# A change to a kernel

A Trainium2 kernel in raw Bass. Each change is traced through the code before it is run; then its result is given, and at the end why.

## The inputs

From the reference program:

~~~python
D_MODEL = 1024
BATCH = 1
SEQ = 512
DEPTH = 1
D_MIX = D_MODEL
ATT_WIDTH = D_MIX // 2
POOL_WIDTH = D_MIX - ATT_WIDTH
HEAD_DIM = 64
N_HEADS = ATT_WIDTH // HEAD_DIM
IDX_HEADS = 4
IDX_DIM = 64
IDX_ROPE_DIM = 32
INDEX_TOPK = 256
POOL_WINDOWS = (2, 4, 8, 16)
N_POOL_GROUPS = len(POOL_WINDOWS)
POOL_CH = POOL_WIDTH // N_POOL_GROUPS
D_FF = 2816
ROPE_THETA = 10000.0
NORM_EPS = 1e-6
Q_BLOCK = 128
IN_SPLITS = (ATT_WIDTH, ATT_WIDTH, ATT_WIDTH, IDX_HEADS * IDX_DIM, IDX_DIM, IDX_HEADS, POOL_WIDTH)
IN_COLS = sum(IN_SPLITS)
GRID_W = 64
CTX_LEN = 256
A_HEADS = 8
A_KV_HEADS = 2
A_GROUPS = A_HEADS // A_KV_HEADS
B_HEADS = 8
B_KV_HEADS = 2
B_GROUPS = B_HEADS // B_KV_HEADS
WINDOW = 128
BLOCK = 128
CONV_WIDTH = 3
LN_EPS = 1e-5
QK_EPS = 1e-6
N_MOD = 6
DEEPNORM_ALPHA = (2.0 * DEPTH) ** 0.25
DEEPNORM_BETA = (8.0 * DEPTH) ** -0.25
OFF_QA = 0
OFF_KA = OFF_QA + A_HEADS * HEAD_DIM
OFF_VA = OFF_KA + A_KV_HEADS * HEAD_DIM
OFF_QB = OFF_VA + A_KV_HEADS * HEAD_DIM
def setup_inputs(seed=0):
    out = dict(first_inputs(seed))
    for name, value in second_inputs(seed + 1).items():
        if name != "x":
            out[name + "_2"] = value
    return out
def setup_inputs(seed=0):
    import zlib
    import numpy as np
    out = dict(_drawn_inputs(seed))
    spreads = {}
    factors = {'ffn1_norm': 4.541,
     'mix_norm': 3.858,
     'q_norm': 8.0,
     'k_norm': 8.0,
     'ffn2_norm': 7.579,
     'ctx_2': 8.0,
     'c_ctx_2': 4.854,
     'b_mod_2': 6.121,
     'b_in_2': 8.0,
     'attn_sink_2': 8.0,
     'q_norm_g_2': 8.0,
     'k_norm_g_2': 8.0,
     'w_branch_a_2': 2.715,
     'w_branch_b_2': 3.194,
     'ln1_b_2': 2.873,
     'conv_b_2': 8.0,
     'ln2_b_2': 2.851}
    for name, (base, spread) in spreads.items():
        noise = np.random.default_rng([zlib.crc32(name.encode()), seed]).standard_normal(out[name].shape)
        drawn = base * np.exp(spread * noise) if base else spread * noise
        out[name] = jnp.asarray(drawn.astype(out[name].dtype))
    for name, factor in factors.items():
        out[name] = (out[name] * factor).astype(out[name].dtype)
    return out
~~~

## The kernel

This version passes the check below. Parts that the changes do not touch are left out, as marked.

~~~python
from contextlib import ExitStack
import numpy as np
import concourse.bass as bass
from concourse import mybir
F32 = mybir.dt.float32
F32R = mybir.dt.float32r
I32 = mybir.dt.int32
ALU = mybir.AluOpType
ACT = mybir.ActivationFunctionType
AX_X = mybir.AxisListType.X
P = 128
D = 1024
S = 512
# ... lines 14 to 20 left out
DH = 64
NH = 8
ATT = NH * DH
NKV = 2
# ... lines 25 to 40 left out
SLAB = 8 * P
# ... lines 42 to 62 left out
    before = np.where(col >= row, np.float32(0), neg)
    after = np.where(col <= row, np.float32(0), neg)
# ... lines 65 to 111 left out
def _build(nc, t, stack):
# ... lines 113 to 121 left out
    def ffn(name, gate, up, up_off, down):
        for n, (f0, nf) in enumerate(PARTS_OF[name]):
            stage(f"{name}_up{n}", 2 * nf, SLAB, lambda i, j, f0=f0: [
# ... lines 125 to 128 left out
    def columns(name, w, first, n):
        stage(name, n, SLAB, lambda i, j: [(0, kview(w)[:, :, bass.ds((i * 4 + j) * P + first, P)])])
# ... lines 131 to 135 left out
    stage("ctxkv", 4, SLAB, lambda i, j: [(0, kview(w_in2)[:, 4 * (j % 2):4 * (j % 2) + 4,
# ... lines 137 to 151 left out
    stage("merge", KT, SLAB, lambda i, j: [
# ... lines 153 to 170 left out
    def at(name, where, cols, dt=F32):
        room, first = where
        base, size = first_byte[room]
        assert (first + cols) * 4 <= size, (name, room)
        return nc.alloc_sbuf_tensor_at(name, [P, cols], dt, offset=base + first * 4)
# ... lines 176 to 180 left out
    region("stats", 3 * S)
    actH = at("actH", ("act", 0), KT * S, F32R)
    actL = at("actL", ("act", KT * S), KT * S, F32R)
    hidH = at("hidH", ("hid", 0), KT * S, F32R)
    hidL = at("hidL", ("hid", KT * S), KT * S, F32R)
    region("raw", SLOTS * SLAB)
    raw = at("raw", ("raw", 0), SLOTS * SLAB)
    region("high", SLOTS * SLAB)
    wH = at("wH", ("high", 0), SLOTS * SLAB, F32R)
    region("low", SLOTS * SLAB)
    wL = at("wL", ("low", 0), SLOTS * SLAB, F32R)
    region("const", N_CONST)
    const = at("const", ("const", 0), N_CONST)
    cols = sb("cols", 4 * P)
    ones = sb("ones", P)
    gain0 = sb("gain0", KT)
    zero = sb("zero", 1)
    rB = at("rB", ("stats", 0), S)
    acc = at("acc", ("stats", S), S)
    sq = at("sq", ("stats", 2 * S), S)
    rn = sb("rn", ST)
    small = sb("small", 4 * 64)
    modc = sb("modc", 48)
    modx = sb("modx", 16)
    silu_c = sb("silu_c", 16)
    gain1 = sb("gain1", 2 * DH)
    gain2 = sb("gain2", 2 * DH)
    region("rope", 4 * ST * DH + 512)
    ropeT = at("ropeT", ("rope", 0), 4 * ST * DH)
    biasx = at("biasx", ("rope", 4 * ST * DH), 512)
    sink = sb("sink", 2 * NH)
    kHA = at("kHA", ("kv", 0), NKV * (CTX + S), F32R)
    kHB = at("kHB", ("kv", 1536), NKV * (CTX + S), F32R)
    kLA = at("kLA", ("free", 8320 - NKV * (CTX + S)), NKV * (CTX + S), F32R)
    kLB = at("kLB", ("rope", 0), NKV * (CTX + S), F32R)
    vA = at("vA", ("kv", 3072), (CT + ST) * NKV * DH)
    vB = at("vB", ("kv", 3840), (CT + ST) * NKV * DH)
    pool_head = sb("pool_head", 16)
    inv_w = sb("inv_w", len(POOL_WINDOWS))
    k_scale = sb("k_scale", ST * NH)
    ssq = sb("ssq", 64)
    stat = sb("stat", 4 * 32)
    ln_col = sb("ln_col", 2 * KT)
    ln_mean = sb("ln_mean", 4 * ST)
    ln_out = sb("ln_out", 2 * KT)
    exp_of_zero = sb("exp_of_zero", 1)
    def cv(name):
        a, w = CONST[name]
        return const[:, a:a + w]
    ident = cv("ident")
    def col(name, n):
        g, first, _ = VEC[name]
        return cols[:, bass.ds(n + (g * P + first), 1)]
    g1 = at("g1", ("free", 0), S)
    sg = at("sg", ("free", S), S)
    ur = at("ur", ("free", 2 * S), S)
    h = at("h", ("free", 3 * S), S)
    xnat = at("xnat", ("hid", 0), ST * D)
    vec_rows = at("vec_rows", ("hid", ST * D), 4 * P)
    mod_raw = at("mod_raw", ("free", 4 * S), 4096)
    mod_acc = at("mod_acc", ("free", 4 * S + 4096), 1024)
    hcH = [at("hcH0", ("kv", 4 * S), 4 * CTX, F32R), at("hcH1", ("free", 12 * S + 9 * P), 4 * CTX, F32R)]
    hcL = [at("hcL0", ("hid", 6 * S), 4 * CTX, F32R), at("hcL1", ("hid", 14 * S), 4 * CTX, F32R)]
    ctx_nat = at("ctx_nat", ("kv", 0), CT * D)
    tA = at("tA", ("free", 0), S)
    tB = at("tB", ("free", S), S)
    u_pool = at("u_pool", ("free", 2 * S), 4 * S)
    work = at("work", ("free", 6 * S), 9 * P)
    v1 = at("v1", ("free", 6 * S + 9 * P), ST * ATT)
    pool_w = at("pool_w", ("free", 10 * S + 9 * P), 4 * P)
    kctx = at("kctx", ("kv", 0), 4 * P)
    rel = at("rel", ("free", 12 * S + 9 * P), 2 * S)
    qiT = at("qiT", ("hid", 0), 4 * S)
    kiT = at("kiT", ("hid", 4 * S), S)
    rel_room = [at(f"rel_i{n}", ("hid", n * S), S) for n in (5, 6, 7, 11, 12, 13, 14, 15)]
    pi = at("pi", ("hid", KT * S), ST * IDX_COLS)
    q1 = at("q1", ("hid", 0), ST * ATT)
    k1 = at("k1", ("hid", KT * S), ST * ATT)
    qT1 = at("qT1", ("kv", 4 * P), NH * P)
    kT1 = at("kT1", ("act", 0), 4 * S)
    attn1 = at("attn1", ("free", 2 * S), ST * ATT)
# ... lines 262 to 267 stand in the diff
    total2A = [at(f"total2A{n}", ("free", (ST + n) * S), S) for n in range(4)]
    total2B = [at(f"total2B{n}", ("kv", (n + 1) * S), S) for n in range(2)]
    total2B += [at(f"total2B{n + 2}", ("const", CONST["causal"][0] + n * S), S) for n in range(2)]
    shifted_q = [at(f"shifted_q{n}", ("stats", n * S), S, F32R) for n in range(3)]
    shifted_q += [at("shifted_q3", ("free", ST * 1536), S, F32R)]
    qB0 = at("qB0", ("raw", 3 * SLAB), NH * P, F32R)
    qA1 = at("qA1", ("raw", 2 * SLAB), NH * P, F32R)
    qB1 = at("qB1", ("raw", 0), NH * P, F32R)
    identR = at("identR", ("const", CONST["causal"][0]), P, F32R)
    maskR = at("maskR", ("const", CONST["sin2"][0]), 2 * P, F32R)
    neg_max = sb("neg_max", 20, F32R)
    unit = sb("unit", DH)
    nat = at("nat", ("free", 0), ST * 1536)
    bias2 = at("bias2", ("free", ST * 1536), 1536)
    tC = at("tC", ("free", ST * 1536 + 1536), 640)
    gates = at("gates", ("hid", 0), 16 * S)
    qA = at("qA", ("act", 0), NH * S, F32R)
    qB = at("qB", ("act", NH * S), NH * S, F32R)
    qA0 = at("qA0", ("const", CONST["cos1"][0]), NH * P, F32R)
    attnT = at("attnT", ("free", 0), 8 * S)
    attnL = at("attnL", ("free", 0), 8 * S, F32R)
    mA = at("mA", ("free", 2 * ST * ATT), S)
    mB = at("mB", ("free", 2 * ST * ATT + S), S)
    cg = at("cg", ("free", 0), 2 * S)
    cu = at("cu", ("free", 2 * S), 2 * S)
    h3 = at("h3", ("free", 6 * S), S)
    sq2 = at("sq2", ("free", 4 * S), 2 * S)
    dev = at("dev", ("free", 10 * S), 2 * S)
    early = at("early", ("free", 7 * S), S)
    ln2_gB = at("ln2_gB", ("kv", 0), D)
    ln2_bB = at("ln2_bB", ("kv", D), D)
    out_nat = at("out_nat", ("free", 8 * S), ST * D)
    aff = at("aff", ("free", 8 * S), 2 * HS)
    ps = stack.enter_context(nc.psum_tensor("ps", [P, 8, 512], F32))
    def sem(name):
        return stack.enter_context(nc.semaphore(name))
    x_in = [sem(f"x_in{n}") for n in range(2 * ST)]
    first_in = sem("first_in")
    vec_in, const_in, misc_in, ctx_in, bias_in = sem("vec_in"), sem("const_in"), sem("misc_in"), sem("ctx_in"), sem("bias_in")
    tables_in = sem("tables_in")
    late_gate = sem("late_gate")
    table_ready = sem("table_ready")
    v_late, v_block = sem("v_late"), sem("v_block")
    raw_in = [sem(f"raw_in{j}") for j in range(SLOTS)]
    mod_in = [sem(f"mod_in{q}") for q in range(2)]
    cleared = sem("cleared")
    hi_ready = sem("hi_ready")
    lo_ready = sem("lo_ready")
    slab_done = sem("slab_done")
    drained_v, drained_a = sem("drained_v"), sem("drained_a")
    v_step, a_step, p_step = sem("v_step"), sem("a_step"), sem("p_step")
    vec_T, cols_ready = sem("vec_T"), sem("cols_ready")
    gain_in, gain_T, gain_ready = sem("gain_in"), sem("gain_T"), sem("gain_ready")
    xT = sem("xT")
    act_hi = sem("act_hi")
    act_ready = sem("act_ready")
    hid_ready = sem("hid_ready")
    sq_ready = sem("sq_ready")
    acc_done = sem("acc_done")
    row_sum, rn_ready, row_bcast = sem("row_sum"), sem("rn_ready"), sem("row_bcast")
    stat_out = sem("stat_out")
    silu_ready = sem("silu_ready")
    h_ready, h_high = sem("h_ready"), sem("h_high")
    silu_c_ready = sem("silu_c_ready")
    mod_half, mod_sum, mod_cols = sem("mod_half"), sem("mod_sum"), sem("mod_cols")
    ctx_T, ctx_drained, hc_ready = sem("ctx_T"), sem("ctx_drained"), sem("hc_ready")
    kctx_ready = sem("kctx_ready")
    idx_rot, idx_T, idx_cols, idx_keys, idx_qk, idx_rel, idx_rel_used = (sem(n) for n in (
        "idx_rot", "idx_T", "idx_cols", "idx_keys", "idx_qk", "idx_rel", "idx_rel_used"))
    qi_zero = sem("qi_zero")
    scored = sem("scored")
    pooled, pool_mm, pool_hi, pool_lo = sem("pooled"), sem("pool_mm"), sem("pool_hi"), sem("pool_lo")
    k_scaled, k_rot = sem("k_scaled"), sem("k_rot")
    q_scaled, q_rot = sem("q_scaled"), sem("q_rot")
    exp_begun = sem("exp_begun")
    qk_sq, qk_rot, qk_T, qk_out = sem("qk_sq"), sem("qk_rot"), sem("qk_T"), sem("qk_out")
    att_qk, q2_rot, q2_T, q2_hi, q2_lo, k2_hi = (sem(n) for n in ("att_qk", "q2_rot", "q2_T", "q2_hi", "q2_lo", "k2_hi"))
    logit, probs, prob_T, probT_a, probT_v, pv, attn_out = (sem(n) for n in (
        "logit", "probs", "prob_T", "probT_a", "probT_v", "pv", "attn_out"))
    lg_done, lg_max, shift_ready, shift_T, shift_row = (sem(n) for n in (
        "lg_done", "lg_max", "shift_ready", "shift_T", "shift_row"))
    q_copied, sink_diag, tables2 = sem("q_copied"), sem("sink_diag"), sem("tables2")
    turned_qk, prob_ready, step_pv, added_p, added_v = (sem(n) for n in (
        "turned_qk", "prob_ready", "step_pv", "added_p", "added_v"))
# ... lines 352 to 381 left out
    def wide(T):
        return T >= ST
    def key_blocks(T):
        near = [b for b in range(T + 1, T + 4) if CT <= b < CT + ST]
        return list(range(CT + ST)) if wide(T) else near + list(range(CT))
    def mask_block(T, s):
        b = key_blocks(T)[s]
        return None if wide(T) or b not in (T + 1, T + 3) or b < CT else (T + 1, T + 3).index(b)
    STEPS2 = [(T, s) for T in range(TILES2) for s in range(len(key_blocks(T)))]
    STEP_OF = {ts: i for i, ts in enumerate(STEPS2)}
# ... lines 392 to 394 left out
    def room_of(n):
        T, head = divmod(n, NH)
        context, band = head // 4 * (CTX + S), cv("band")
        near, odd = context + CTX + (T - 1) * P, n % 2
        if wide(T):
# ... lines 400 to 409 left out
    def four(T):
        return slice(0, 5) if wide(T) else slice(DH, DH + 5)
# ... lines 412 to 480 left out
    flat = ps[:].rearrange("p b n -> p (b n)")
    def prob2(T, s, kv):
        ring, first = (prob2B, STEP_OF[ST, 0]) if wide(T) else (prob2A, 0)
        return ring[(STEP_OF[T, s] - first) % 4 * 2 + kv]
    def total2(T, kv):
        return (total2B if wide(T) else total2A)[T % 2 * 2 + kv]
# ... lines 487 to 489 left out
    def queries(T, kv):
        if T in QUERY_HOME:
            return four_heads(QUERY_HOME[T][:, kv * S:(kv + 1) * S])
        q = (qB if wide(T) else qA)[:].rearrange("p (m s) -> p m s", m=NH)
# ... lines 494 to 497 left out
    def added_to(T, s, kv):
        adds = [(t, e, v) for t, e in STEPS2 for v in range(NKV) if added_by_pool(t, e)]
        return adds.index((T, s, kv)) + 1
    def added_by_pool(T, s):
        return 0 < s < last_step(T) if wide(T) else True
# ... lines 503 to 508 left out
    def turned(n, branch):
# ... lines 510 to 515 left out
        high, low = ((b[:].rearrange("p (v s) -> p v s", v=NKV)) for b in ((kHA, kHB)[branch], (kLA, kLB)[branch]))
        if what == "c":
            return src, high[own, :, 0:CTX], low[own, :, 0:CTX], high[other, :, 0:CTX]
        src = ps[own, TURN_BANK[n], :]
        return src, high[own, h, CTX:], low[own, h, CTX:], high[other, h, CTX:]
# ... lines 521 to 532 left out
        for to, frm in ((0, half), (half, 0)):
# ... lines 534 to 558 left out
    def _(sp):
# ... lines 560 to 567 left out
        def slab(st, i, j, first=False):
            if not first:
                sp.wait_ge(lo_ready, (i * 4 + (st["base"] + j - 3)) * 2)
            if st["name"] == "merge" and isinstance(i, int) and i == 0 and j >= 2:
                sp.wait_ge(total_done, ST)
                if j == 3:
                    sp.wait_ge(turned_qk, 2 * STEP_OF[ST, last_step(ST)] + 2)
            if st["name"] == "merge" and i == 1 and j == 0:
                sp.wait_ge(turned_qk, 2 * STEP_OF[ST + 1, last_step(ST + 1)] + 2)
            for c, src, *rows in st["sources"](i, j):
                k, n = src.shape[1], src.shape[2]
                dst = raw[rows[0] if rows else slice(0, P), j * SLAB + c * P:j * SLAB + c * P + k * n].rearrange(
# ... lines 580 to 621 left out
    def _(pool):
# ... lines 623 to 629 left out
        def lows(st, i, then=None, slots=range(SLOTS), halves=(0, 1)):
            for j in slots:
                a, w = j * SLAB, st["width"]
# ... lines 633 to 685 left out
        def add_probs(T, e, kv):
            if not added_by_pool(T, e):
                return
            total, first = total2(T, kv), 1 if wide(T) else 0
            pool.wait_ge(prob_ready, 2 * STEP_OF[T, e] + kv + 1)
            if e > first:
                pool.wait_ge(added_p, added_to(T, e - 1, kv))
            elif not wide(T):
# ... lines 694 to 696 left out
            before = prob2(T, 0, kv) if wide(T) and e == first else total
            G.tensor_tensor(total[:], before[:], prob2(T, e, kv)[:], ALU.add).then_inc(added_p, 1)
# ... lines 699 to 702 left out
        for st in stages:
# ... lines 704 to 722 left out
            else:
# ... lines 724 to 735 left out
                if st["name"] == "merge":
# ... lines 737 to 741 left out
                    for kv in range(NKV):
                        sink_added(0, kv)
                    for T, e in STEPS2:
# ... lines 745 to 748 left out
                        for kv in range(NKV):
# ... lines 750 to 778 left out
    def _(pe):
# ... lines 780 to 795 left out
        def feature_tiles(name, opH, opL, ready, K=KT, drained=drained_v, after=None, late=None, peel=0, during=None, tail=None,
                          first=None, paired=False):
            st = stage_of[name]
            def body(i, js=range(SLOTS)):
                for j in js:
                    pe.wait_ge(drained, i * 4 + (drain_base[name] + j - 3))
                    for k in range(K):
# ... lines 803 to 806 left out
                        a = j * SLAB + k * P
# ... lines 808 to 831 left out
        def slab_pair(name, ready, K, after=None):
            st, d0 = stage_of[name], drain_base[name]
            for ks in (range(K - 1), (K - 1,)):
                for j in range(2):
                    for k in ks:
# ... lines 837 to 841 left out
                        a = j * SLAB + k * P
# ... lines 843 to 848 left out
        def token_tiles(name, width, bank0, before, after=None, tiles=None, inside=None, bank_free=None):
            st = stage_of[name]
            before()
            for j in range(SLOTS):
                for kk in range(2):
                    k, a = 2 * j + kk, j * SLAB + kk * width
# ... lines 855 to 901 left out
        def first_slabs():
# ... lines 903 to 919 left out
            for j in range(1, SLOTS):
                pe.wait_ge(drained_v, 4 + [X_BANK[m] for m in X_LAST].index(j) + 1)
                for k in range(KT):
                    if k in (0, KT // 2):
                        pe.wait_ge(lo_ready, j * 2 + (1 if k == 0 else 2))
                    a = j * SLAB + k * P
# ... lines 926 to 940 left out
        def token_halves(name, ready, K, seen, early, hook):
            st, d0 = stage_of[name], drain_base[name]
            slab_pair(name, ready, K)
            for j in range(2, SLOTS):
                pe.wait_ge(lo_ready, (st["base"] + j + 1) * 2)
                pe.wait_ge(drained_v, d0 + j - 3)
                for k in range(K):
                    a = j * SLAB + k * P
# ... lines 949 to 952 left out
            for half in range(2):
                for j in range(SLOTS):
# ... lines 955 to 959 left out
                    for k in range(K):
                        a = j * SLAB + k * P
# ... lines 962 to 989 left out
        def third_slabs():
            st, d0 = stage_of["f3_up0"], drain_base["f3_up0"]
            for half in range(2):
                for js in ((0, 1, 2), (3,)):
                    for k in range(KT):
                        for j in js:
# ... lines 996 to 1002 left out
                            a = j * SLAB + k * P
# ... lines 1004 to 1070 left out
        for j in range(SLOTS):
            pe.wait_ge(lo_ready, (st["base"] + j + 1) * 2)
            for kk in range(4):
                if (j, kk) == (2, 2):
                    row_sums(1)
                k, a = 4 * (j % 2) + kk, j * SLAB + kk * 256
# ... lines 1077 to 1112 left out
        for j in range(SLOTS):
            pe.wait_ge(lo_ready, (st["base"] + j + 1) * 2)
            pe.wait_ge(drained_v, drain_base["ctxkv"] + j + 1)
            for k in range(KT):
                a = j * SLAB + k * P
# ... lines 1118 to 1226 left out
        def logits2(n):
# ... lines 1228 to 1243 left out
            for key, w in pieces:
                out = flat[:, at_col:at_col + w]
                if wide(T):
# ... lines 1247 to 1252 left out
        def shift_rows(T, kv):
# ... lines 1254 to 1262 left out
            nc.tensor.transpose(flat[0:5, shift_col(T, kv):][:, 0:P], maxima_of(T, kv).bitcast(F32), ident).then_inc(shift_T, 1)
        def turned_logits(T, e, kv):
            i, a = STEP_OF[T, e], kv * (CTX + S) + key_blocks(T)[e] * P
            kH, kL, rows = (kHB, kLB, slice(0, P)) if wide(T) else (kHA, kLA, slice(0, DH + 5))
# ... lines 1267 to 1270 left out
            else:
                pe.wait_ge(prob_ready, 2 * i - 1 + kv)
# ... lines 1273 to 1282 left out
            mm.then_inc(turned_qk, 1)
        def step_values(T, e):
            v, b = (vB if wide(T) else vA), key_blocks(T)[e]
            pe.wait_ge(prob_ready, 2 * STEP_OF[T, e] + 2)
# ... lines 1287 to 1290 left out
            for kv, half in enumerate((lower, upper)):
                mm = product(ps[half, 7, :], v[:, b * NKV * DH + kv * DH:][:, 0:DH], prob2(T, e, kv)[:],
                             e == 0, e == last_step(T))
            mm.then_inc(step_pv, 1)
        def totals_spread(T):
            if wide(T):
                pe.wait_ge(added_v, 2 * (T - ST) + 2)
            else:
                pe.wait_ge(added_p, added_to(T, last_step(T), 1))
# ... lines 1300 to 1306 left out
        def second_attention():
            for T, e in STEPS2:
# ... lines 1309 to 1333 left out
                if (T, e) == STEPS2[-1]:
# ... lines 1335 to 1337 left out
        def out1_part(j, ks):
            for k in ks:
                if j == 0 and k < 4:
                    pe.wait_ge(hid_ready, NF + 4 + k + 1)
                a = j * SLAB + k * P
# ... lines 1343 to 1369 left out
        def turn2(n):
# ... lines 1371 to 1382 left out
            else:
                src = [kctx[:, (m % 2 * NKV + m // 2) * P:] for m in range(4)]
# ... lines 1385 to 1399 left out
        def merge_part(j, ks):
            pe.wait_ge(lo_ready, (merge_base + j + 1) * 2)
            for k in ks:
                if j == 0:
                    pe.wait_ge(attn_low, len(HIGHS) if k >= 4 else highs_to("tile", 3))
                a = j * SLAB + k * P
# ... lines 1406 to 1413 left out
        for before in LAST_VALUES[last_step(TILES2 - 1) + 1]:
# ... lines 1415 to 1419 left out
        for j in range(SLOTS):
            pe.wait_ge(lo_ready, (merge_base + 4 + j + 1) * 2)
            pe.wait_ge(drained_v, drain_base["merge"] + j + 1)
            for k in range(KT):
                a = j * SLAB + k * P
# ... lines 1425 to 1454 left out
    def _(act):
# ... lines 1456 to 1467 left out
        def split(st, i, j):
            if st is None:
                return
            a, w = j * SLAB, st["width"]
# ... lines 1472 to 1502 left out
        for k in range(KT):
            act.wait_ge(xT, k + 1)
            nc.scalar.activation(tile(actH, k), bank(X_BANK[k]), ACT.Copy, scale=gain0[:, k:k + 1]).then_inc(act_hi, 1)
# ... lines 1506 to 1544 left out
        def normed(name, gain, acc0):
            def drain(i, j):
                m = i * 4 + j
                act.wait_ge(drained_v, i * 4 + (drain_base[name] + j + 1))
                nc.scalar.activation(tile(actH, m), tile(x, m), ACT.Copy, scale=col(gain, m)).then_inc(act_hi, 1)
# ... lines 1550 to 1566 left out
        def token_stage(name, bank0, into, width, wait=None, first=None, order=range(ST)):
# ... lines 1568 to 1577 left out
            for q in order:
                if name == "v":
                    act.wait_ge(v_block, q + 1)
                nc.scalar.activation(into[:, q * width:(q + 1) * width], bank(bank0 + q, width), ACT.Copy,
                                     scale=rn[:, q:q + 1]).then_inc(drained_a, ST // len(order))
# ... lines 1583 to 1622 left out
        def pool_high(g):
            act.wait_ge(pool_mm, g + 1)
            nc.scalar.activation(tile(hidH, 4 + g), bank(POOL_BANK[g]), ACT.Copy,
                                 scale=col("pool_scale", g)).then_inc(pool_hi, 1)
# ... lines 1627 to 1633 left out
        def exps(n):
# ... lines 1635 to 1637 left out
            nc.scalar.activation(p, p, ACT.Exp, scale=-1.0, bias=stat[:, c:c + 1],
# ... lines 1639 to 1643 left out
        nc.scalar.activation(exp_of_zero[:], zero[:], ACT.Exp).then_inc(exp_begun, 1)
# ... lines 1645 to 1664 left out
        def modulated(i, j):
            m = i * 4 + j
            act.wait_ge(drained_v, i * 4 + (drain_base["f2_down2"] + j + 1))
            nc.scalar.activation(tile(actH, m), tile(x, m), ACT.Identity, scale=modc[:, bass.ds(m + 8, 1)],
                                 bias=modc[:, bass.ds(m, 1)]).then_inc(act_hi, 1)
        for n in range(len(PARTS)):
            slabs(f"f2_up{n}", 0, silu(f"f2_up{n}"), (lambda i: load_mod(i + 8)) if n == 0 else None)
            slabs(f"f2_down{n}", 0, nothing if n < 2 else modulated)
        for g in range(3):
            slabs(f"proj{g}", 0, nothing)
        def gate(i, j):
            act.wait_ge(slab_done, i * 4 + (stage_of["gates"]["base"] + j + 1))
            nc.scalar.activation(tile(gates, i * 4 + j), bank(j), ACT.Sigmoid,
                                 bias=col("b_gate", i * 4 + j)).then_inc(drained_a, 1)
        def turned_high(n, branch):
            act.wait_ge(q2_T, n + 1)
            src, high, _, copy = turned(n, branch)
            nc.scalar.activation(high, src, ACT.Copy).then_inc(q2_hi, 1)
            if copy is not None:
                nc.scalar.activation(copy, src, ACT.Copy).then_inc(k2_hi, 1)
        def last_gates(i):
            merge = stage_of["merge"]
            for piece in EARLY_PARTS[:6]:
                turned_high(*piece)
            gate(i, 0)
            act.wait_ge(lo_ready, merge["base"] * 2)
            for piece in EARLY_PARTS[6:9]:
                turned_high(*piece)
            queries_copied(0, 0)
            queries_copied(0, 1)
            gate(i, 1)
            split(merge, 0, 0)
            nc.scalar.activation(exp_of_zero[:], zero[:], ACT.Exp).then_inc(exp_begun, 1)
            turned_high(*EARLY_PARTS[9])
            split(merge, 0, 1)
            nc.scalar.activation(identR[:], ident, ACT.Copy).then_inc(tables2, 1)
            for n, a in enumerate((0, 2 * P)):
                nc.scalar.activation(maskR[:, n * P:(n + 1) * P], cv("band")[:, a:a + P], ACT.Copy).then_inc(tables2, 1)
            turned_high(*EARLY_PARTS[10])
            act.wait_ge(lo_ready, (merge["base"] + 1) * 2)
            for piece in EARLY_PARTS[11:]:
                turned_high(*piece)
            maxima_rounded(0, 0)
            gate(i, 2)
            sink_term(0, 0)
            maxima_rounded(0, 1)
            sink_term(0, 1)
        def maxima_rounded(T, kv):
            act.wait_ge(lg_max, T * NH + 4 * kv + 4)
            if T >= 2:
                act.wait_ge(shift_T, 2 * (T - 2) + kv + 1)
            a = T % 2 * NH + 4 * kv
            nc.scalar.activation(maxima_of(T, kv)[:, 1:5], stat[:, a:a + 4], ACT.Copy,
                                 scale=-(DH ** -0.5) if wide(T) else 1.0).then_inc(shift_ready, 1)
        def queries_copied(T, kv):
            rows = upper if wide(T) else lower
            if T >= 2:
                act.wait_ge(turned_qk, 2 * STEP_OF[T - 2, last_step(T - 2)] + kv + 1)
            act.wait_ge(q2_hi, parts_to(2 * T + 3 + kv, 0) if 0 < T < ST else parts_to(2 + kv, 0) if T == 0 else len(TURN_PARTS))
            nc.scalar.activation(four_heads(shifted_q[T % 2 * 2 + kv][rows, :]), queries(T, kv)[rows], ACT.Copy).then_inc(q_copied, 1)
        def sink_term(T, kv):
            a = 64 + T % 2 * NH + 4 * kv
            act.wait_ge(sink_sum, 2 * T + kv + 1)
            nc.scalar.activation(stat[:, a:a + 4], stat[:, a:a + 4], ACT.Exp).then_inc(sink_exp, 1)
            act.wait_ge(sink_exp, 2 * T + kv + 1)
            if T >= 2:
                act.wait_ge(total_done, T - 1)
            for m in range(4):
                ins = nc.scalar.activation(total2(T, kv)[:, m * P:(m + 1) * P], ident, ACT.Copy, scale=stat[:, a + m:a + m + 1])
            ins.then_inc(sink_diag, 1)
        def values_copied(T):
            act.wait_ge(step_pv, STEP_OF[T, last_step(T)] + 1)
            nc.scalar.activation(result(attnT, T), four_heads(bank(7)), ACT.Copy).then_inc(values_out, 1)
        def attended_high(what, n):
            act.wait_ge(attn_out, GROUPS1 + (ST if what == "tile" else n + 1))
            nc.scalar.activation(attended(actH, what, n), attended(attnT, what, n), ACT.Copy).then_inc(attn_high, 1)
        def turned_probs(T, e, kv):
            i = STEP_OF[T, e]
            act.wait_ge(turned_qk, 2 * i + kv + 1)
            if e + STEP_OF[T, 0] - STEP_OF[T // ST * ST, 0] >= 4:
                t, b = STEPS2[i - 4]
                act.wait_ge(step_pv, i - 3)
                if b == last_step(t) and wide(t):
                    act.wait_ge(added_v, 2 * (t - ST) + kv + 1)
# ... lines 1749 to 1754 stand in the diff
                    act.wait_ge(slab_done, stage_of["merge"]["base"])
# ... lines 1756 to 1763 stand in the diff
                if e in (1, 2) and T + 1 < TILES2:
                    queries_copied(T + 1, e - 1)
                if (T, e) in ROUNDED_AT:
                    maxima_rounded(T + 1, ROUNDED_AT[T, e])
                if e == last_step(T) and T + 1 < ST:
                    sink_term(T + 1, 0)
                if e == 0 and 0 < T < ST:
                    sink_term(T, 1)
                if e == 0 and T > 0:
                    values_copied(T - 1)
                for piece in HIGHS_AT.get((T, e), ()):
                    attended_high(*piece)
                if (T, e) in SPLIT_AT:
                    split(stage_of["merge"], 0, SPLIT_AT[T, e])
        nc.scalar.activation(exp_of_zero[:], zero[:], ACT.Sigmoid).then_inc(table_ready, 1)
        slabs("gates", 0, gate, last=last_gates)
        second_attention()
        values_copied(TILES2 - 1)
        attended_high(*HIGHS[-1])
        act.wait_ge(drained_a, drain_base["gates"] + 16)
        nc.scalar.activation(tile(gates, 15), tile(gates, 15), ACT.Sigmoid).then_inc(late_gate, 1)
        nc.scalar.activation(exp_of_zero[:], zero[:], ACT.Sqrt).then_inc(table_ready, 1)
        slabs("merge", 0, nothing)
        def square(e):
            act.wait_ge(centred, e + 1)
            if e >= 2:
                act.wait_ge(sq_added, e - 1)
            nc.scalar.activation(part(sq2, e), part(dev, e), ACT.Square).then_inc(sq_ready, 1)
        def affine(n):
            half, k = n // KT, n % KT
            act.wait_ge(normed_x, n + 1)
            if n >= 2:
                act.wait_ge(act_low, n - 1)
            for into, done in ((aff[:, (n % 2) * HS:][:, 0:HS], shifted), (half_of(actH, k, half), act_hi)):
                nc.scalar.activation(into, half_of(x, k, half), ACT.Identity, scale=ln_col[:, k:k + 1],
                                     bias=ln_col[:, KT + k:KT + k + 1]).then_inc(done, 1)
        out2, third = stage_of["out2"], stage_of["f3_up0"]
        split(out2, 1, 0)
        split(out2, 1, 1)
        square(0)
        split(out2, 1, 2)
        square(1)
        split(out2, 1, 3)
        for e in range(2, 8):
            square(e)
        def moment_root(half):
            act.wait_ge(ln_var, half + 1)
            nc.scalar.activation(small[:, 16 + 2 * half:18 + 2 * half], small[:, 2 * half:2 * half + 2],
                                 ACT.Sqrt).then_inc(ln_root, 1)
        split(third, 0, 0)
        moment_root(0)
        square(8)
        split(third, 0, 1)
        affine(0)
        affine(1)
        square(9)
        split(third, 0, 2)
        affine(2)
        affine(3)
        square(10)
        split(third, 0, 3)
        affine(4)
        square(11)
        for n in range(5, KT):
            affine(n)
        moment_root(1)
        nc.scalar.activation(exp_of_zero[:], zero[:], ACT.Silu).then_inc(table_ready, 1)
        for n in range(KT, 2 * KT):
            affine(n)
        def conv(name, n0):
            def drain(i, j):
                chan = i * 2 + (PARTS3[n0][0] + j // 2 + (NF if j % 2 else 0))
                buf = (cg, cu)[j % 2][:, (j // 2) * S:(j // 2 + 1) * S]
                act.wait_ge(slab_done, i * 4 + (stage_of[name]["base"] + j + 1))
                act.wait_ge(hid_ready, i * 2 + (2 * (NF + KT) + PARTS3[n0][0] + j // 2 - 1))
                nc.scalar.activation(buf, bank(j), ACT.Identity, scale=col("conv_w1", chan),
                                     bias=col("conv_b", chan)).then_inc(conv_c, 1)
                if j % 2:
                    gbuf = cg[:, (j // 2) * S:(j // 2 + 1) * S]
                    act.wait_ge(drained_v, i * 4 + (drain_base[name] + j))
# ... lines 1844 to 1853 left out
        def squared(n, first=0):
# ... lines 1855 to 1858 left out
            nc.scalar.activation(tile(sq2, p % 2)[:, first:], src, ACT.Square, scale=D ** -0.5,
                                 bias=ssq[:, 8 + q:9 + q], accum_out=ssq[:, 32 + n:33 + n]).then_inc(fin_sq, 1)
        def squared_early(q):
            nc.scalar.activation(early[:, q % 2 * 256:][:, 0:256], bank(4 + q, 256), ACT.Square, scale=D ** -0.5,
# ... lines 1863 to 1897 left out
    def _(dve):
# ... lines 1899 to 2020 left out
        def last_down(name, scale, gain, act0, hi0, sq0, acc0):
            st, d0 = stage_of[name], drain_base[name]
            link(V.memset(acc[:], 0.0))
            def body(i):
                for j in range(SLOTS):
                    m = i * 4 + j
                    dve.wait_ge(slab_done, i * 4 + (st["base"] + j + 1))
                    V.scalar_tensor_tensor(tile(x, m), bank(j), scale, tile(x, m), ALU.mult, ALU.add).then_inc(drained_v, 1)
# ... lines 2029 to 2082 left out
        kc = kctx[:].rearrange("p (q v b d) -> p q v b d", q=CT, v=NKV, b=2)
# ... lines 2084 to 2187 left out
        def masked(n, src):
# ... lines 2189 to 2192 left out
            V.tensor_tensor_reduce(out=prob_of(n)[:, 0:u["W"]], in0=src, in1=u["mask"],
                                   scale=-(DH ** -0.5), scalar=3e38, op0=ALU.add, op1=ALU.min,
# ... lines 2195 to 2226 left out
        def maximum(n):
            T, head = divmod(n, NH)
            at_col, pieces, mask = room_of(n)
            room = flat[:, at_col:at_col + sum(w for _, w in pieces)]
# ... lines 2231 to 2234 left out
            if wide(T):
                V.tensor_reduce(into, room, AX_X, ALU.max).then_inc(lg_max, 1)
            else:
                V.tensor_tensor_reduce(out=room, in0=room, in1=mask, scale=-(DH ** -0.5), scalar=sink[:, NH + head:][:, 0:1],
                                       op0=ALU.add, op1=ALU.min, accum_out=into).then_inc(lg_max, 1)
        def shift_spread(T, kv):
            rows, c = four(T), shift_col(T, kv)
            dve.wait_ge(shift_T, 2 * T + kv + 1)
            if T >= 2:
                dve.wait_ge(turned_qk, 2 * STEP_OF[T - 2, last_step(T - 2)] + kv + 1)
            V.tensor_tensor(four_heads(shifted_q[T % 2 * 2 + kv][rows, :]),
                            flat[0:5, c:c + P].unsqueeze(1).broadcast_to([5, 4, P]),
                            const[0:5, 1:5].unsqueeze(2).broadcast_to([5, 4, P]), ALU.mult).then_inc(shift_row, 1)
        def last_add(T, kv):
            e, total = last_step(T), total2(T, kv)
            dve.wait_ge(prob_ready, 2 * STEP_OF[T, e] + kv + 1)
            dve.wait_ge(added_p, added_to(T, e - 1, kv))
# ... lines 2252 to 2272 left out
        def second_attention():
            for T, e in STEPS2:
# ... lines 2275 to 2281 left out
                if e == 0 and wide(T - 1):
                    for kv in range(NKV):
# ... lines 2284 to 2291 left out
            for kv in range(NKV):
# ... lines 2293 to 2333 left out
        def pairs_of(q):
            return nat[:, q * 1536:][:, 0:(NH + NKV) * P].rearrange("p (h b d) -> p h b d", b=2, d=DH)
# ... lines 2336 to 2352 left out
        HB = NH + NKV
# ... lines 2354 to 2362 left out
        for q in range(ST):
# ... lines 2364 to 2366 left out
            for n, first, heads in ((0, 0, NH), (1, NH, NKV)):
# ... lines 2368 to 2370 left out
        def turned_low(n, branch):
            src, high, low, copy = turned(n, branch)
# ... lines 2373 to 2375 left out
            V.tensor_tensor(low, src, high.bitcast(F32), ALU.subtract).then_inc(q2_lo, 1)
# ... lines 2377 to 2555 left out
        def turned_sum(q, first, into, done):
            V.tensor_tensor_reduce(out=out_block(ST + q)[:, first:first + 256], in0=bank(4 + q, 256, first),
                                   in1=zero[:, 0:1].broadcast_to([P, 256]), scale=1.0, scalar=0.0, op0=ALU.add, op1=ALU.add,
# ... lines 2559 to 2664 left out
~~~

## The check

Each version is built for the chip and then run in the instruction-level simulator with its race detector on. The run must end, and the outputs must be finite and agree with the reference within bounds. A version can fail by a data race, a semaphore race, a deadlock, NaN or inf, wrong values, a read of memory that it has not written, or a refusal by the build. The simulator fills memory that was never written with NaN and refuses most reads of bytes that still belong to an earlier tile.

## Change 1, to the kernel above

~~~diff
--- before.py
+++ after.py
@@ -262,6 +262,7 @@
     prob1 = [at(f"prob1_{n}", ("act", 8 * S + n * 768), 768) for n in range(3)]
     probT1 = at("probT1", ("act", 8 * S + 3 * 768), 2 * 768)
     prob2A = [at(f"prob2A{n}", (("high", "low")[n // 4], 2 * SLAB + n % 4 * S), S) for n in range(8)]
+    both2A = [at(f"both2A{n}", (("high", "low")[n // 2], 2 * SLAB + n % 2 * 2 * S), 2 * S) for n in range(4)]
     prob2B = [at(f"prob2B{n}", ("free", 8 * S + n * S), S) for n in range(4)]
     prob2B += [at(f"prob2B{n + 4}", ("free", 8320 - NKV * (CTX + S) + n * S), S) for n in range(3)]
     prob2B += [at("prob2B7", ("kv", 0), S)]
@@ -1749,6 +1750,13 @@
                 else:
                     act.wait_ge(added_p, added_to(t, max(b, 1) if wide(t) else b, kv))
             nc.scalar.activation(prob2(T, e, kv)[:], bank(4 + kv), ACT.Exp, scale=DH ** -0.5).then_inc(prob_ready, 1)
+        def both_probs(T, e):
+            i = STEP_OF[T, e]
+            act.wait_ge(turned_qk, 2 * i + 2)
+            if i >= 4:
+                act.wait_ge(step_pv, i - 3)
+                act.wait_ge(added_p, added_to(*STEPS2[i - 4], 1))
+            nc.scalar.activation(both2A[i % 4][:], flat[:, 4 * S:6 * S], ACT.Exp, scale=DH ** -0.5).then_inc(prob_ready, 2)
         def second_attention():
             for T, e in STEPS2:
                 if (T, e) == (0, 0):
@@ -1756,8 +1764,11 @@
                     nc.scalar.activation(tile(gates, 15), bank(3), ACT.Identity, bias=col("b_gate", 15)).then_inc(drained_a, 1)
                 if e == 0 and ST <= T < ST + 3:
                     maxima_rounded(T, 1)
-                for kv in range(NKV):
-                    turned_probs(T, e, kv)
+                if wide(T):
+                    for kv in range(NKV):
+                        turned_probs(T, e, kv)
+                else:
+                    both_probs(T, e)
                 if (T, e) in TURN_AT:
                     for branch in range(2):
                         turned_high(TURN_AT[T, e], branch)
~~~

### Trace

1. Hunk by hunk.
 - Hunk 1 adds `both2A[0..3]`, each [P, 2*S] F32, in regions `high` and `low` from `2 * SLAB`, over the bytes of `prob2A`.
 - Hunk 2 adds `both_probs(T, e)` on the scalar engine. It waits on `turned_qk`, `step_pv` and `added_p`, reads PSUM through `flat[:, 4 * S:6 * S]`, writes `both2A[i % 4]` and adds 2 to `prob_ready`.
 - Hunk 3 makes narrow tiles (T < ST = 4) call `both_probs`. Wide tiles keep two `turned_probs`.

2. Do the new names cover the bytes that readers take under the old names? `prob2A` n sits in `("high", "low")[n // 4]` at `2 * SLAB + n % 4 * S`, and `prob2` returns index `STEP % 4 * 2 + kv` for a narrow tile.
 - Step 0: n = 0, 1, so high at 2048 and 2560. `both2A[0]` is high at 2048 to 3071.
 - Step 1: n = 2, 3, so high at 3072 and 3584. `both2A[1]` is high at 3072 to 4095.
 - Step 2: n = 4, 5, so low at 2048 and 2560. `both2A[2]` is low at 2048.
 - Step 3: n = 6, 7, and `both2A[3]` is low at 3072.
 The largest end is 4096 columns, equal to `SLOTS * SLAB`, so the assertion in `at` holds. No new bytes are taken. The first S columns are kv 0 and the next S are kv 1, so each read through `prob2` meets freshly written bytes.

3. Is the PSUM operand the right pair of banks? `flat` is `"p b n -> p (b n)"` over [P, 8, 512], so columns 2048 to 3071 are banks 4 and 5. The old call read `bank(4 + kv)`, which is the same pair in the same order. The Trainium skill's advanced-details page says trn2 allows several PSUM banks to be read by one instruction; 1024 elements are within ScalarE's 4K PSUM free dimension. The output is SBUF F32 with 1024 elements, matching the input. The function, scale and absent bias are unchanged, so the values are the same.

4. How many narrow steps are there? With CT = 2 and ST = 4, T = 0 has blocks 2, 3 plus two context blocks, 4 steps. T = 1 and T = 2 have 5 each, and T = 3 has 4, giving 18, i = 0 to 17. The wide tiles start at i = 18. The ring index `i % 4` equals that of `prob2` throughout, since `first` is 0 for narrow tiles.

5. Are both banks complete when read? `turned_logits` ends in `mm.then_inc(turned_qk, 1)`, once per (step, kv). The new wait is 2i + 2: 2 at i = 0, 20 at i = 9, 36 at i = 17. Each is reached only when kv 1 of that step has completed, and TensorE matmuls complete in program order, as the TensorE page states. Both banks are therefore finished.

6. Can PE overwrite bank 4 or 5 while the joint read runs? The printed branch is `pe.wait_ge(prob_ready, 2 * i - 1 + kv)`. For i = 1, kv 0 needs 1 and kv 1 needs 2. `prob_ready` goes from 0 to 2 when the whole joint read completes, so both waits open only afterwards. At i = 10, the values needed are 19 and 20, and the counter goes 18 to 20 in one move. At i = 18, the first wide step, they are 35 and 36, and the last narrow add gives 36. The single increment only delays kv 0, so no bank is written under the read.

7. Does the larger increment break another waiter? `add_probs` waits for `2 * STEP_OF[T, e] + kv + 1`, and `step_values` for `2 * STEP_OF + 2`. All are greater-or-equal waits, satisfied at 2i + 2 exactly when both halves are written. The total after 18 steps is 36, as before, so the wide counts are unmoved. Only the scalar engine's queue is shown raising `prob_ready`, in order. An increment above 1 on a compute instruction also has a counterpart in `then_inc(drained_a, ST // len(order))`; the hardware update itself is one event attached to the engine instruction.

8. Can the overwrite of a ring slot race its readers? Slot i % 4 was last used by step i - 4, read by PE in `step_values` and by Pool in `add_probs`.
 - PE: `step_pv` rises once per step after the kv 1 product; waiting for i - 3 covers step i - 4. At i = 4 the wait is 1; at i = 17 it is 14.
 - Pool: `added_by_pool` is True for every narrow (T, s), so `added_to(T, s, 1)` is 2(i - 4) + 2. At i = 4 that is 2, at i = 17 it is 28. The counter passes it only after both kv adds; the printed add carries `added_p`, and each add with e above `first` also waits on its predecessor.
 The old condition `e + STEP_OF[T, 0] - STEP_OF[T // ST * ST, 0] >= 4` reduces to i >= 4 for T < 4. The `added_v` branch needs `wide(t)`, never true here, so no wait is lost.

9. Is the first write of slots 0 to 3 safe against the old contents of `wH` and `wL`? The first steps formerly wrote after `turned_qk` 2i + 1, and now after 2i + 2, which is later on the same queues. `split(merge, 0, 0)` and `split(merge, 0, 1)` use slab slots 0 and 1, ending at column 2048, and do not meet these bytes. The later overwrite of slots 2 and 3 through `SPLIT_AT` keeps its place; its inner waits are left out, but PE's and Pool's reads are unchanged.

10. Can the delayed kv 0 exponential close a cycle? The joint instruction needs `turned_logits(i, 1)`, which needs prob_ready 2i, the previous step. On the scalar queue nothing stood between the two old calls, so every scalar result that kv 1 needs (`shift_ready`, `q_copied`, `sink_diag`) was already issued earlier. `queries_copied`, `maxima_rounded` and `sink_term` keep their places after the call. Pool's kv 0 add needs only `prob_ready`. A cycle would need a PE item between kv 0 and kv 1 that waits on this step's kv 0 exponential; this step's `step_values` waits for both kv, so it cannot stand there. PE's loop order and the i = 0 branch of `turned_logits` are left out.

11. Does the wide ring start cleanly? Wide tiles use `prob2B` and `turned_probs`, whose wait starts four steps into the wide part, so it never looks back at narrow slots. `total2A` and `attnT` handling is unaltered.

12. Weighing: the riskiest access is the two-bank read of banks 4 and 5 against PE's next logits, closed by `pe.wait_ge(prob_ready, 2 * i - 1 + kv)` with the counter moving by 2 on completion. Slot reuse is closed by `step_pv` and the kv 1 `added_p` wait. The remaining doubt lies in PE's unprinted loop order. The forecast is that the version passes.

Verdict before the run: it passes the check (chance of passing: 88 in 100).

### Result

The version read memory that it had not written, or went out of bounds.

~~~text
RuntimeError: Attempt to read data for sbuf tensor prob2A0_109 (id: 98) accessed memory that's potentially conflicting with
  - both2A0_117 (line 175, 
~~~

## Trying a fix

The message refuses a read through prob2A0_109 (id 98) because its bytes still belong to both2A0_117; the cut text's line 175 belongs to both2A0 and is the allocation in `at`. At step 0 `both_probs` writes `both2A[0]`, high columns 2048 to 3071. Readers in `step_values` and `add_probs` still take `prob2(T, e, kv)[:]`, here the separate tensor `prob2A[0]`, 2048 to 2559. Step 2 of the trace compared bytes only, but the simulator also tracks which tensor wrote them. The added allocation and the write through it set this off; `prob2A` 1 to 7 have the same slip. Writer and readers need one tensor per slot pair. Making `prob2A` column views of `both2A` supplies it for all eight halves and every caller of `prob2`, and keeps the joint write.

~~~diff
--- before.py
+++ after.py
@@ -262,6 +262,6 @@
     prob1 = [at(f"prob1_{n}", ("act", 8 * S + n * 768), 768) for n in range(3)]
     probT1 = at("probT1", ("act", 8 * S + 3 * 768), 2 * 768)
-    prob2A = [at(f"prob2A{n}", (("high", "low")[n // 4], 2 * SLAB + n % 4 * S), S) for n in range(8)]
     both2A = [at(f"both2A{n}", (("high", "low")[n // 2], 2 * SLAB + n % 2 * 2 * S), 2 * S) for n in range(4)]
+    prob2A = [both2A[n // 2][:, n % 2 * S:(n % 2 + 1) * S] for n in range(8)]
     prob2B = [at(f"prob2B{n}", ("free", 8 * S + n * S), S) for n in range(4)]
     prob2B += [at(f"prob2B{n + 4}", ("free", 8320 - NKV * (CTX + S) + n * S), S) for n in range(3)]
~~~

Index 2r + kv now views columns kv * S onward of `both2A[r]`, the same bytes as before, so each reader names the tensor that was written. Callers apply `[:]` to a view; `queries(T, kv)[rows]` already slices a view with one index. No space, wait or count changes. The first fault stopped the run early, so a cycle or race through PE's unprinted order could still show, as could an unprinted use of `prob2A`. Passing remains likely. Chance of passing: 85 in 100.

The patched version passed the check.

The run confirms that the refusal goes once writer and readers share one tensor, and that no further fault shows in the full check. It only quieted the check: addresses, instructions and waits are as before, and the patched version was not run on a chip. The joint exponential stays and nothing is given up. The views cover all eight halves, and the printed code shows no other place to mend.

## Why change 1 failed

The deciding rule is the checker's, from the check's text: most reads are refused while their bytes belong to another tensor, even at equal addresses. Before the change, `nc.scalar.activation(prob2(T, e, kv)[:], ...)` wrote under the readers' own tensor; that protected them. By the code, a chip would find the exponentials at those addresses after `prob_ready`, so only the checker objects; no chip run is shown.

The trace in hindsight. Step 2 went wrong. It found the exact overlap and then closed with "each read through `prob2` meets freshly written bytes". It assumed that equal addresses are enough and never tested the tensor under which the bytes were written. The printed code showed two separate `at(...)` calls, each reaching `nc.alloc_sbuf_tensor_at`, with the write moved to one and the reads left on the other.

Step 12 ranked the two-bank PSUM read as the riskiest access and left out the narrow reads through `prob2`. Recounted, the 18 steps, the `prob_ready` total of 36 and the slot-reuse waits of steps 4 to 8 agree with the printed lines, and the patched version passed with them unchanged.

Step 10 also overstated two points, neither behind this failure. It said that Pool's kv 0 add needs only `prob_ready`, but for e above `first` the printed `add_probs` also waits on `added_p`, and the body of its `elif not wide(T):` branch is left out. It listed `sink_diag` among the results already issued, but for T = 1 to 3 `sink_term(T, 1)` comes after the joint call at e = 0, as it came after the two old calls.

To carry over. When a change gives fixed-address bytes a second allocation and moves only some of the accesses to it, compare each reader's tensor with that of the last write to its bytes, as well as the addresses: this checker refuses most reads through one tensor of bytes last written through the other, even if the offsets match.
